# A change to a kernel

A Trainium2 kernel in raw Bass. Each change is traced through the code before it is run; then its result is given, and at the end why.

## The inputs

From the reference program:

~~~python
D_MODEL = 1024
BATCH = 1
SEQ = 512
DEPTH = 2
N_MIXERS = 2
MEM_LEN = 256
EPS = 1e-6
HG_HEADS = 8
HG_DIM = D_MODEL // HG_HEADS
HG_WIDTH = HG_HEADS * HG_DIM
HG_CHUNK = 64
GM_CHUNK = 128
GM_GROUPS = 8
GM_WIDTH = 2 * D_MODEL
GM_GROUP_DIM = GM_WIDTH // GM_GROUPS
XA_HEADS = 4
XA_DIM = D_MODEL // XA_HEADS
XA_WIDTH = XA_HEADS * XA_DIM
D_FF = 2816
N_HGRN = (DEPTH + 1) // 2
N_GMLP = DEPTH // 2
HG_IN = 4 * HG_WIDTH + XA_WIDTH
GM_IN = 2 * GM_WIDTH + XA_WIDTH
kernel_name = "hybrid_hgrn2_gmlp_memory_macaron"
_drawn_inputs = setup_inputs
def setup_inputs(seed: int = 0) -> dict:
    key = jax.random.key(seed)
    ks = iter(jax.random.split(key, 32))
    def nrm(shape, scale):
        return jax.random.normal(next(ks), shape, jnp.float32) * scale
    def gain(shape):
        return 1.0 + nrm(shape, 0.05)
    return {
        "x": nrm((BATCH, SEQ, D_MODEL), 1.0),
        "mem": nrm((BATCH, MEM_LEN, D_MODEL), 1.0),
        "mem_norm": gain((D_MODEL,)),
        "lb_logits": nrm((DEPTH + 1, HG_WIDTH), 0.1),
        "ffn1_norm": gain((DEPTH, D_MODEL)),
        "ffn1_w_in": nrm((DEPTH, D_MODEL, 2 * D_FF), D_MODEL ** -0.5),
        "ffn1_w_out": nrm((DEPTH, D_FF, D_MODEL), D_FF ** -0.5),
        "mix_norm": gain((DEPTH, D_MODEL)),
        "mem_w_kv": nrm((DEPTH, D_MODEL, 2 * XA_WIDTH), D_MODEL ** -0.5),
        "hgrn_w_in": nrm((N_HGRN, D_MODEL, HG_IN), D_MODEL ** -0.5),
        "hgrn_gnorm": gain((N_HGRN, HG_DIM)),
        "hgrn_w_out": nrm((N_HGRN, HG_WIDTH + XA_WIDTH, D_MODEL), (HG_WIDTH + XA_WIDTH) ** -0.5),
        "gmlp_w_in": nrm((N_GMLP, D_MODEL, GM_IN), D_MODEL ** -0.5),
        "gmlp_ln_g": gain((N_GMLP, GM_WIDTH)),
        "gmlp_ln_b": nrm((N_GMLP, GM_WIDTH), 0.02),
        "gmlp_w_s": nrm((N_GMLP, GM_GROUPS, GM_CHUNK, GM_CHUNK), GM_CHUNK ** -0.5),
        "gmlp_b_s": 1.0 + nrm((N_GMLP, GM_GROUPS, GM_CHUNK), 0.1),
        "gmlp_w_out": nrm((N_GMLP, GM_WIDTH + XA_WIDTH, D_MODEL), (GM_WIDTH + XA_WIDTH) ** -0.5),
        "ffn2_norm": gain((DEPTH, D_MODEL)),
        "ffn2_w_in": nrm((DEPTH, D_MODEL, 2 * D_FF), D_MODEL ** -0.5),
        "ffn2_w_out": nrm((DEPTH, D_FF, D_MODEL), D_FF ** -0.5),
        "final_norm": gain((D_MODEL,)),
    }
def setup_inputs(seed=0):
    import zlib
    import numpy as np
    out = dict(_drawn_inputs(seed))
    spreads = {}
    factors = {'mem_norm': 8.0,
     'lb_logits': 49.357,
     'gmlp_ln_g': 18.53,
     'gmlp_ln_b': 46.871,
     'hgrn_gnorm': 5.54,
     'gmlp_b_s': 6.622,
     'ffn2_norm': 6.035}
    for name, (base, spread) in spreads.items():
        noise = np.random.default_rng([zlib.crc32(name.encode()), seed]).standard_normal(out[name].shape)
        drawn = base * np.exp(spread * noise) if base else spread * noise
        out[name] = __import__('jax').numpy.asarray(drawn.astype(out[name].dtype))
    for name, factor in factors.items():
        out[name] = (out[name] * factor).astype(out[name].dtype)
    return out
~~~

## The kernel

This version passes the check below. Parts that the changes do not touch are left out, as marked.

~~~python
from contextlib import ExitStack
import numpy as np
import concourse.bass as bass
from concourse import mybir
from concourse.alu_op_type import AluOpType as ALU
F32 = mybir.dt.float32
F32R = mybir.dt.float32r
I32 = mybir.dt.int32
ACT = mybir.ActivationFunctionType
AX_X = mybir.AxisListType.X
P = 128
EPS = 1e-6
D = 1024
DB = D // P
T = 512
MEM = 256
MB = MEM // P
# ... lines 18 to 28 left out
KU = 8
LANES = 4
VECTORS = (("mem_norm", DB), ("ffn1_norm", 2 * DB), ("mix_norm", 2 * DB), ("ffn2_norm", 2 * DB),
           ("final_norm", DB), ("lb_logits", 3 * DB), ("hgrn_gnorm", 1), ("gmlp_ln_g", GB), ("gmlp_ln_b", GB))
ROWS = {}
_at = 0
for _name, _n in VECTORS:
    ROWS[_name] = _at
    _at += _n
NROWS = _at
# ... lines 39 to 50 left out
def hybrid_trunk(nc, a, out):
# ... lines 52 to 59 left out
    def blocks_of(w):
        return w.rearrange("(kb p) c -> p kb c", p=P)
# ... lines 62 to 69 left out
    GAINS = [ROWS["ffn1_norm"], ROWS["mix_norm"], ROWS["ffn2_norm"],
             ROWS["ffn1_norm"] + DB, ROWS["mix_norm"] + DB, ROWS["ffn2_norm"] + DB, ROWS["final_norm"]]
    k_scratch = nc.dram_tensor("k_scratch", (16, P, MEM), F32).ap()
    v_scratch = nc.dram_tensor("v_scratch", (16, P, MEM), F32).ap()
    KV_QUADS = ("k", "k", "v", "v", "k", "k", "v", "v")
    def kv_turn_of(it):
        return KV_QUADS[:it].count(KV_QUADS[it])
    with ExitStack() as ctx:
        def sb(name, shape, dt=F32):
            return ctx.enter_context(nc.sbuf_tensor(name, shape, dt))
        sems = {}
        def sem(name):
            if name not in sems:
                sems[name] = ctx.enter_context(nc.semaphore(name))
            return sems[name]
        x = sb("x", [P, DB, T])
# ... lines 86 to 89 left out
        ident = sb("ident", [P, P])
        ones = sb("ones", [P, P])
        vecs = sb("vecs", [P, NROWS])
# ... lines 93 to 97 left out
        q_row = sb("q_row", [P, P])
        small = sb("small", [P, 96])
        with nc.sbuf_tensor("h_hi", [P, DB, T], F32R) as h_hi, nc.sbuf_tensor("h_lo", [P, DB, T], F32R) as h_lo:
            pass
        out_rows = sb("out_rows", [P, 2 * DB, T])[:, 0:DB, :].rearrange("p b t -> p (b t)").rearrange(
            "p (tb c) -> p tb c", tb=TB)
        with nc.sbuf_tensor("act_hi", [P, 24, T], F32R) as act_hi, nc.sbuf_tensor("act_lo", [P, 24, T], F32R) as act_lo:
            pass
        work = sb("work", [P, 48, T])
        acc = [ctx.enter_context(nc.psum_tensor(f"acc{i}", [P, T], F32)) for i in range(LANES)]
        mix = [ctx.enter_context(nc.psum_tensor(f"mix{i}", [P, T], F32)) for i in range(4)]
        sq_sum, sq_one = sq[:, 0, :], sq[:, 1, :]
# ... lines 110 to 116 stand in the diff
        def f32(ap):
            return ap.bitcast(F32)
        def loop(eng, lo, hi, body):
            if hi - lo == 1:
                body(lo)
            else:
                with eng.Fori(lo, hi) as it:
                    body(it)
        def stand_alone(eng):
            eng.sem_inc(sem("wait_passed"), 1)
        def ahead(q, j):
            return (q, j + 2) if j + 2 < LANES else (q + 1, j - 2)
# ... lines 129 to 141 left out
        class Attention:
            def __init__(self, layer, phase, kv_at, tmp_at):
                self.layer, self.ph = layer, phase
                self.kT = work[:, kv_at:kv_at + 4, :].rearrange("p b (k m) -> p (b k) m", k=2)
                self.v = work[:, kv_at + 4:kv_at + 8, :].rearrange("p h (mb c) -> p h mb c", mb=MB)
                self.qT = work[:, tmp_at:tmp_at + 4, :]
                self.p = work[:, tmp_at + 4:tmp_at + 6, :].rearrange("p b (k m) -> p (b k) m", k=2)
                self.pT = work[:, tmp_at + 6:tmp_at + 8, :]
            def load(self, pool):
# ... lines 151 to 154 left out
                b = DB * self.layer
                pool.dma_start(self.kT, k_scratch[b:b + DB].rearrange("b p m -> p b m")).then_inc(sem("kv_loaded"), 16)
                pool.dma_start(self.v.rearrange("p h mb c -> p (h mb) c"),
                               v_scratch[b:b + DB].rearrange("b p c -> p b c")).then_inc(sem("kv_loaded"), 16)
            def tensor(self, pe, s):
                if s % 2 == 0 and 0 <= (s - 4) // 2 < XH and s >= 4:
# ... lines 161 to 163 left out
                    for dv in range(2):
                        for mb in range(MB):
                            m = pe.matmul(mix[2 + dv][:], self.v[:, h, mb, dv * P:(dv + 1) * P], self.pT[:, mb, :],
                                          start=(mb == 0), stop=(mb == MB - 1))
                    m.then_inc(sem("pv_done"), 1)
                if s % 2 == 0 and s >= 2 and (s - 2) // 2 < XH:
# ... lines 170 to 176 left out
                    for tb in range(TB):
                        for d in range(2):
                            m = pe.matmul(mix[tb // 2][:, (tb % 2) * MEM:(tb % 2 + 1) * MEM],
# ... lines 180 to 182 left out
                if s % 2 == 1 and s >= 3 and (s - 3) // 2 < XH:
# ... lines 184 to 188 left out
                    for mb in range(MB):
                        for tb in range(TB):
                            m = pe.transpose(mix[2 + mb][:, tb * P:(tb + 1) * P],
                                             self.p[:, tb, mb * P:(mb + 1) * P], ident[:])
                    m.then_inc(sem("p_turned"), 1)
            def vector(self, dve, s):
                if 1 <= s <= 2 * XH:
# ... lines 196 to 199 left out
                    dve.tensor_tensor(self.qT[:, u % 4, :], acc[u % LANES][:], rstd[:], ALU.mult).then_inc(acc_read, 1)
                if s % 2 == 1 and s >= 3 and (s - 3) // 2 < XH:
# ... lines 202 to 204 left out
                    for b in range(2):
                        dve.tensor_reduce(mx[:, 2 * b:2 * b + 2], mix[b][:].rearrange("p (k m) -> p k m", k=2), AX_X,
                                          ALU.max).then_inc(sem("max_done"), 1)
                    dve.wait_ge(sem("max_done"), 2 * (n + 1))
                    dve.tensor_scalar(neg, mx, -XSCALE, None, ALU.mult).then_inc(sem("neg_max_ready"), 1)
                if s % 2 == 1 and s >= 5 and (s - 5) // 2 < XH:
                    h = (s - 5) // 2
                    n = XH * self.layer + h
                    for dv in range(2):
                        b = 16 + 2 * h + dv
                        dve.wait_ge(sem("o_mem_hi"), 2 * n + dv + 1)
                        dve.tensor_tensor(act_lo[:, b, :], mix[2 + dv][:], f32(act_hi[:, b, :]),
                                          ALU.subtract).then_inc(sem("o_mem_lo"), 1)
                if s % 2 == 1 and s >= 3 and (s - 3) // 2 < XH:
# ... lines 219 to 222 left out
                    for tb in range(TB):
                        dve.tensor_scalar(self.p[:, tb, :], self.p[:, tb, :], inv[:, tb:tb + 1], None,
                                          ALU.mult).then_inc(sem("p_ready"), 1)
            def scalar(self, act, s):
                if s % 2 == 1 and s >= 5 and (s - 5) // 2 < XH:
# ... lines 228 to 230 left out
                    for dv in range(2):
                        act.activation(act_hi[:, 16 + 2 * h + dv, :], mix[2 + dv][:],
                                       ACT.Copy).then_inc(sem("o_mem_hi"), 1)
# ... lines 234 to 243 left out
                if s % 2 == 0 and s >= 4 and (s - 4) // 2 < XH:
# ... lines 245 to 249 left out
                    for mb in range(MB):
                        act.activation(self.pT[:, mb, :], mix[2 + mb][:], ACT.Copy).then_inc(sem("pT_ready"), 1)
        class Hgrn:
# ... lines 253 to 263 left out
            def tensor(self, pe, h, j, finish):
# ... lines 265 to 307 left out
                if j == 3:
                    pe.wait_ge(sem("o_squared"), n + 1)
                    pe.matmul(mix[2][:], ones[:], tmp[:, 4, :], start=True, stop=True).then_inc(sem("oss_done"), 1)
            def unit_of(self, h, j):
                return LANES * (self.ph.q0 + 2 + h) + j
            def vector(self, dve, h, j, own, mixer, finish):
                n = h - 1
                if j == 0:
                    if mixer:
                        dve.wait_ge(sem("khat_ready"), n + 1)
                        dve.wait_ge(unit_done, self.unit_of(h, 0))
                        dve.tensor_tensor(tmp[:, 2, :], acc[3][:], rstd[:], ALU.mult).then_inc(acc_read, 1)
                    if finish:
                        dve.wait_ge(sem("o_rstd"), n)
                        dve.scalar_tensor_tensor(tmp[:, 5, :], mix[1][:], vecs[:, ROWS["hgrn_gnorm"]:ROWS["hgrn_gnorm"] + 1],
                                                 tmp[:, 5, :], ALU.mult, ALU.mult).then_inc(sem("o_scaled"), 1)
                    if own:
# ... lines 325 to 327 left out
                        dve.tensor_tensor(tmp[:, 0, :], acc[0][:], rstd[:], ALU.mult).then_inc(acc_read, 1)
                    if mixer:
# ... lines 330 to 333 left out
                        dve.copy_predicated(self.a_m, self.mask, mix[2][:]).then_inc(sem("a_masked"), 1)
                    if finish:
                        dve.wait_ge(sem("o_hi"), n)
                        dve.tensor_tensor(act_lo[:, h - 2, :], tmp[:, 4, :], f32(act_hi[:, h - 2, :]),
                                          ALU.subtract).then_inc(sem("o_lo"), 1)
                if j == 2:
                    if own:
# ... lines 341 to 343 left out
                        dve.tensor_tensor(tmp[:, 2, :], acc[1][:], rstd[:], ALU.mult).then_inc(acc_read, 1)
                    if mixer:
                        dve.wait_ge(sem("kv_done"), n + 1)
                        for c in range(NCH - 1):
# ... lines 348 to 351 left out
                            else:
                                dve.wait_ge(sem("state_done"), (NCH - 1) * n + c)
                                dve.scalar_tensor_tensor(dst, self.state[:, P * (c - 1):P * c], self.decay[:, c:c + 1],
                                                         kv_c, ALU.mult, ALU.add).then_inc(sem("state_done"), 1)
# ... lines 356 to 362 left out
                if j == 3 and own:
                    dve.wait_ge(unit_done, self.unit_of(h, 3))
                    dve.tensor_tensor(self.vT, acc[2][:], rstd[:], ALU.mult).then_inc(acc_read, 1)
# ... lines 366 to 370 left out
                    dve.tensor_tensor(tmp[:, 2, :].rearrange("p (c t) -> p c t", t=CHUNK),
                                      b3[:, :, CHUNK - 1:CHUNK].to_broadcast([P, NCH, CHUNK]), b3,
                                      ALU.subtract).then_inc(sem("rest_ready"), 1)
# ... lines 374 to 379 left out
            def scalar(self, act, h, j, own, mixer, finish):
                n = h - 1
                g_at = self.ph.g0 + 2 * XH + LANES * h
                if j == 0:
                    if finish:
                        act.wait_ge(sem("oss_done"), n)
                        act.activation(tmp[:, 5, :], mix[2][:], ACT.Ln, bias=small[:, 40:41],
                                       scale=1.0 / P).then_inc(sem("o_log"), 1)
                        act.wait_ge(sem("o_log"), n)
                        act.activation(tmp[:, 5, :], tmp[:, 5, :], ACT.Exp, scale=-0.5).then_inc(sem("o_rstd"), 1)
                    if mixer:
                        act.wait_ge(acc_read, g_at)
                        act.activation(tmp[:, 3, :], tmp[:, 2, :], ACT.Exp, scale=-1.0).then_inc(sem("g_exp"), 1)
                        act.wait_ge(sem("g_exp"), n + 1)
                        act.activation(tmp[:, 3, :], tmp[:, 3, :], ACT.Identity, bias=ones[:, 0:1]).then_inc(sem("g_den"), 1)
                    if own:
                        act.wait_ge(acc_read, g_at + 1)
                        act.activation(tmp[:, 1, :], tmp[:, 0, :], ACT.Exp, scale=-1.0).then_inc(sem("q_exp"), 1)
                        act.wait_ge(sem("q_exp"), h + 1)
                        act.activation(tmp[:, 1, :], tmp[:, 1, :], ACT.Identity, bias=ones[:, 0:1]).then_inc(sem("q_den"), 1)
                    if mixer:
                        act.wait_ge(sem("v_turned"), n + 1)
                        act.activation(self.v_t, mix[3][:], ACT.Copy).then_inc(sem("v_t_ready"), 1)
                        act.wait_ge(sem("khat_turned"), n + 1)
                        act.activation(self.khat_t, mix[0][:], ACT.Copy).then_inc(sem("khat_t_ready"), 1)
                    if finish:
                        act.wait_ge(sem("o_gated"), n)
                        act.activation(act_hi[:, h - 2, :], tmp[:, 4, :], ACT.Copy).then_inc(sem("o_hi"), 1)
                if j == 2 and own:
                    act.wait_ge(acc_read, g_at + 2)
                    act.activation(tmp[:, 3, :], tmp[:, 2, :], ACT.Exp, scale=-1.0).then_inc(sem("f_exp"), 1)
# ... lines 411 to 414 left out
                if j == 3:
                    if mixer:
# ... lines 417 to 419 left out
                        act.activation(tmp[:, 4, :], mix[1][:], ACT.Square).then_inc(sem("o_squared"), 1)
                    if own:
                        act.wait_ge(sem("b_ready"), h + 1)
                        act.activation(self.eb, self.b, ACT.Exp).then_inc(sem("eb_ready"), 1)
                        act.activation(self.enb, self.b, ACT.Exp, scale=-1.0).then_inc(sem("enb_ready"), 1)
                        act.wait_ge(sem("rest_ready"), h + 1)
                        act.activation(tmp[:, 2, :], tmp[:, 2, :], ACT.Exp).then_inc(sem("rest_exp"), 1)
            def pool(self, pool, h, j, own, mixer, finish):
                n = h - 1
                if j == 0:
                    if finish:
                        pool.wait_ge(sem("g_ready"), n)
                        pool.wait_ge(sem("o_scaled"), n)
                        pool.tensor_tensor(tmp[:, 4, :], tmp[:, 5, :], self.sg, ALU.mult).then_inc(sem("o_gated"), 1)
                    if mixer:
# ... lines 435 to 437 left out
                        pool.tensor_tensor(self.sg, tmp[:, 2, :], tmp[:, 3, :], ALU.mult).then_inc(sem("g_ready"), 1)
                if j == 2 and own:
                    pool.wait_ge(sem("f_ready"), h + 1)
                    stand_alone(pool)
                    pool.tensor_scalar(self.k, tmp[:, 3, :], -1.0, 1.0, ALU.mult, ALU.add).then_inc(sem("k_ready"), 1)
                if j == 3 and own:
# ... lines 444 to 447 left out
                    pool.tensor_tensor(self.kinv, self.k, self.enb, ALU.mult).then_inc(sem("qdec_ready"), 1)
                    pool.wait_ge(sem("rest_exp"), h + 1)
                    pool.tensor_tensor(self.khat, self.k, tmp[:, 2, :], ALU.mult).then_inc(sem("khat_ready"), 1)
                    pool.wait_ge(sem("q_sig"), h + 1)
                    pool.tensor_tensor(self.q, tmp[:, 0, :], tmp[:, 1, :], ALU.mult).then_inc(sem("q_ready"), 1)
                    pool.wait_ge(sem("q_ready"), h + 1)
                    pool.tensor_tensor(self.qdec, self.q, self.eb, ALU.mult).then_inc(sem("qdec_ready"), 1)
        class Gmlp:
# ... lines 456 to 483 left out
            def setup_vector(self, dve, s):
                if s == 2:
                    dve.wait_ge(sem("ws_turned"), 1)
                    for b in range(2):
                        dve.tensor_copy(pair[:, b, :], mix[b][:]).then_inc(sem("wt_ready"), 1)
                if s == 3:
                    dve.wait_ge(sem("row_sums_done"), 1)
                    for b in range(2):
                        dve.tensor_copy(sq[:, b, :], mix[2 + b][:]).then_inc(sem("row_sums_ready"), 1)
# ... lines 493 to 503 left out
            def v_vector(self, dve, it, j, first=False):
                c = LANES * it + j
                if not (first and j == 0):
# ... lines 507 to 510 left out
                    dve.tensor_tensor(tmp[:, b, :], acc[(j - 1) % LANES][:], rstd[:], ALU.mult).then_inc(acc_read, 1)
# ... lines 512 to 526 left out
            def v_scalar(self, act, it, j, first=False):
                c = LANES * it + j
                if not (first and j < 2):
                    act.wait_ge(sem("v_blk_turned"), c - 1)
                    act.activation(work[:, c - 2, :], mix[(j - 2) % 2][:], ACT.Copy).then_inc(sem("v_stored"), 1)
# ... lines 532 to 535 left out
            def u_vector(self, dve, it, j):
# ... lines 537 to 542 left out
                dve.tensor_tensor(tmp[:, j % 2, :], acc[j][:], rstd[:], ALU.mult).then_inc(acc_read, 1)
            def u_scalar(self, act, it, j):
                c = LANES * it + j
                act.wait_ge(acc_read, self.ph.g0 + 2 * XH + GB + c + 1)
                act.activation(work[:, 24 + c, :], tmp[:, j % 2, :], ACT.Gelu).then_inc(sem("u_ready"), 1)
            def norm_vector(self, dve, bt, j):
# ... lines 549 to 553 left out
                for n in range(TB):
                    dve.tensor_scalar(tmp[:, 2 + j % 2, P * n:P * (n + 1)], work[:, m, P * n:P * (n + 1)],
                                      self.mean_var[:, n, 0:1], self.v_rstd[:, n:n + 1], ALU.subtract,
                                      ALU.mult).then_inc(sem("v_normed"), 1)
# ... lines 558 to 566 left out
            def mix_vector(self, dve, bt, j):
# ... lines 568 to 572 left out
                dve.scalar_tensor_tensor(q_row[:], self.row_sums[:, g, :], vecs[:, bass.ds(ROWS["gmlp_ln_b"] + m, 1)],
                                         bs_all[:, g, :], ALU.mult, ALU.add).then_inc(sem("q_row_ready"), 1)
# ... lines 575 to 577 left out
                dve.scalar_tensor_tensor(t.rearrange("p (n t) -> p n t", n=TB),
# ... lines 579 to 581 left out
                                         ALU.mult, ALU.add).then_inc(sem("mixed_ready"), 1)
            def rest_vector(self, dve, bt, j):
                m, t = LANES * bt + j, tmp[:, 4 + j % 2, :]
                dve.wait_ge(sem("mix_hi"), m + 1)
                dve.tensor_tensor(act_lo[:, m, :], t, f32(act_hi[:, m, :]), ALU.subtract).then_inc(sem("mix_lo"), 1)
            def mix_pool(self, pool, bt, j):
# ... lines 588 to 591 left out
                pool.tensor_tensor(t, t, work[:, 24 + m, :], ALU.mult).then_inc(sem("mix_prod"), 1)
            def mix_scalar(self, act, bt, j):
                m = LANES * bt + j
                act.wait_ge(sem("mix_prod"), m + 1)
                act.activation(act_hi[:, m, :], tmp[:, 4 + j % 2, :], ACT.Copy).then_inc(sem("mix_hi"), 1)
        v_stats_sb = sb("v_stats_sb", [P, TB, 4, 6])
        in_phases = [i for i, (kind, _) in enumerate(phases) if kind.endswith("_in")]
# ... lines 599 to 606 left out
        def _(sp):
            for mb in range(MB):
                sp.dma_start(mem_raw[:, mb, :], a["mem"][0, mb * P:(mb + 1) * P, :]).then_inc(sem(f"mem_loaded{mb}"), 16)
# ... lines 610 to 616 left out
            for it, kind in enumerate(KV_QUADS):
                w, turn = kv_w[it // 4], kv_turn_of(it) % 2
                for j in range(LANES):
# ... lines 620 to 623 left out
                    else:
# ... lines 625 to 627 left out
                        sp.dma_start(raw[:, j].rearrange("p (k z) c -> p k (z c)", z=2),
                                     w[:, 4 * kh:4 * kh + 4, DB * P + MEM * head:DB * P + MEM * (head + 1)]
                                     ).then_inc(w_loaded[j], 16)
            n_ffn = 0
            for kind, ph in phases:
# ... lines 633 to 638 left out
                elif kind == "hgrn_in":
                    w = hgrn_w[0]
                    def body(it):
                        for j in range(LANES):
                            load(ph.q0 + it, j, w[:, :, cols(4 * DB + LANES * it + j)])
                    loop(sp, 0, 2, body)
                    def body(h):
                        for j in range(LANES):
                            load(ph.q0 + 2 + h, j, w[:, :, cols(DB * j + h)])
# ... lines 648 to 655 left out
                else:
                    w = (ffn_w[n_ffn] if kind == "ffn_out" else hgrn_w if kind == "hgrn_out" else gmlp_w)[1]
                    rows = OUT_ROWS[kind]
                    def body(it):
                        for r, (w0, _, nkb) in enumerate(rows):
                            for g in range(LANES):
                                load(ph.q0 + len(rows) * it + r, g, w[:, w0:w0 + nkb, cols(LANES * it + g)], nkb)
                    loop(sp, 0, 2, body)
                    n_ffn += kind == "ffn_out"
            out_v = out[0].rearrange("(tb p) c -> p tb c", p=P)
            for tb in range(TB):
                sp.wait_ge(sem("rows_by_vector" if tb % 2 == 0 else "rows_by_scalar"), tb // 2 + 1)
                sp.dma_start(out_v[:, tb, :], out_rows[:, tb, :]).then_inc(sem("stored"), 16)
            sp.wait_ge(sem("stored"), 16 * TB)
# ... lines 670 to 684 stand in the diff
                    pe.matmul(acc[3][:, mb * P:(mb + 1) * P], tmp[:, 5, mb * P:(mb + 1) * P], ident[:], start=True,
                              stop=True)
                pe.wait_ge(sem("rows_loaded"), 16 * (len(VECTORS) - 1))
                pe.transpose(acc[3][:, MEM:MEM + NROWS], vec_rows[0:NROWS, :],
                             ident[0:NROWS, 0:NROWS]).then_inc(sem("vecs_turned"), 1)
            def turn_x(u):
                if u == 0:
                    pe.wait_ge(sem("x_loaded"), 16)
                if u >= 2:
                    pe.wait_ge(sem("x_ready"), u - 1)
                for tb in range(TB):
                    m = pe.transpose(mix[2 + u % 2][:, tb * P:(tb + 1) * P], x_raw[:, tb, u * P:(u + 1) * P], ident[:])
                m.then_inc(sem("x_turned"), 1)
            def unit(q, j, operands, bank, start, stop, each=None):
                pe.wait_ge(w_lo_ready, LANES * q + j + 1)
                last = len(operands) - 1
                for i, (hi, lo) in enumerate(operands):
                    if each:
                        each(i)
                    pe.matmul(bank, w_hi[:, j, i, :], hi, start=(start and i == 0), stop=False)
                    pe.matmul(bank, w_hi[:, j, i, :], lo, start=False, stop=False)
                    m = pe.matmul(bank, w_lo[:, j, i, :], hi, start=False, stop=(stop and i == last))
# ... lines 707 to 713 stand in the diff
                    if first and j == 2:
                        pe.wait_ge(sem("vecs_ready"), 1)
                    if first and j == 3:
                        pe.wait_ge(sem("vecs_ready"), 2)
                    if not first:
                        if KV_QUADS[it - 1] == "k":
                            pe.wait_ge(acc_read, LANES * turn + j - 3)
                        else:
                            pe.wait_ge(sem("v_staged"), LANES * kv_turn_of(it - 1) + j + 1)
                    unit(it, j, mem_parts, acc[j][:, 0:MEM], True, True, mem_block if first and j == 0 else None)
                    if first and j == 1:
# ... lines 725 to 727 left out
            def v_quad(it):
                for j in range(LANES):
# ... lines 730 to 738 left out
                    for kk in range(4):
                        k = 4 * kh + kk
                        for mb in range(MB):
                            bank, toks = acc[2 * p + mb][:, 0:MEM], slice(mb * P, (mb + 1) * P)
                            pe.matmul(bank, mem_hi[:, k, toks], top[:, kk, :], start=(k == 0), stop=False)
                            pe.matmul(bank, mem_hi[:, k, toks], rest[:, kk, :], start=False, stop=False)
                            m = pe.matmul(bank, mem_lo[:, k, toks], top[:, kk, :], start=False, stop=(k == DB - 1))
# ... lines 746 to 748 left out
            h_parts = [(h_hi[:, k, :], h_lo[:, k, :]) for k in range(DB)]
            def in_unit(ph, s, it, j, first=False):
                def each(i):
                    pe.wait_ge(h_lo_ready, DB * s + i + 1)
# ... lines 753 to 755 left out
                unit(ph.q0 + it, j, h_parts, acc[j][:], True, True, each if first and j == 0 else None)
                if first and j == 0:
                    pe.wait_ge(sq_sum_ready, DB * (s + 1))
                    pe.matmul(mix[3][:], ones[:], sq_sum, start=True, stop=True).then_inc(ss_done, 1)
            s = n_ffn = 0
            for i, (kind, ph) in enumerate(phases):
# ... lines 762 to 801 left out
                else:
                    rows = OUT_ROWS[kind]
                    def body(it, beside=None):
                        for r, (_, a0, nkb) in enumerate(rows):
                            parts = [(act_hi[:, a0 + k, :], act_lo[:, a0 + k, :]) for k in range(nkb)]
                            for g in range(LANES):
# ... lines 808 to 818 left out
                                unit(ph.q0 + len(rows) * it + r, g, parts, acc[g][:], r == 0, r == len(rows) - 1,
# ... lines 820 to 824 left out
                    def turn_out(it, g):
                        for gg in ([g - 1] if g else []) + ([g] if g == LANES - 1 else []):
                            m_ = LANES * it + gg
                            pe.wait_ge(xg_ready, DB * s + m_ + 1)
                            for tb in range(TB):
                                m = pe.transpose(mix[gg][:, tb * P:(tb + 1) * P], tmp[:, 4 + gg % 2, tb * P:(tb + 1) * P],
                                                 ident[:])
# ... lines 832 to 848 left out
                        n_ffn += 1
                    continue
            pe.wait_ge(sq_sum_ready, DB * (s + 1))
            pe.wait_ge(acc_read, Phase.group)
            for tb in range(TB):
                m = pe.matmul(acc[0][:, tb:tb + 1], sq_sum[:, tb * P:(tb + 1) * P], ones[:, 0:1], start=True, stop=True)
            m.then_inc(ss_done, 1)
        @block.vector
        def _(dve):
            def lo(q, j, nkb=KU):
                dve.wait_ge(w_hi_ready, LANES * q + j + 1)
                dve.tensor_tensor(w_lo[:, j, 0:nkb], raw[:, j, 0:nkb], f32(w_hi[:, j, 0:nkb]), ALU.subtract).then_inc(w_lo_ready, 1)
# ... lines 861 to 881 stand in the diff
            dve.tensor_scalar(mss, mss, 1.0 / D, EPS, ALU.mult, ALU.add).then_inc(sem("mem_var"), 1)
            dve.wait_ge(sem("mem_std"), 1)
            dve.reciprocal(mss, mss).then_inc(sem("mem_rstd"), 1)
            dve.wait_ge(sem("mem_rstd"), 1)
            for mb in range(MB):
                dve.tensor_scalar(tmp[:, 5, mb * P:(mb + 1) * P], ones[:], mss[:, mb:mb + 1], None,
                                  ALU.mult).then_inc(sem("mem_rstd_wide"), 1)
            lo(0, 2)
            dve.wait_ge(sem("vecs_turned"), 2)
            dve.tensor_copy(rstd[:, 0:MEM], acc[3][:, 0:MEM]).then_inc(sem("mem_rstd_ready"), 1)
            dve.tensor_copy(vecs[:], acc[3][:, MEM:MEM + NROWS]).then_inc(sem("vecs_ready"), 1)
            dve.wait_ge(sem("mem_rstd_ready"), 1)
            def take_x(u):
                dve.wait_ge(sem("x_turned"), u + 1)
                dve.tensor_copy(x[:, u, :], mix[2 + u % 2][:]).then_inc(sem("x_ready"), 1)
            def lower_bounds():
                lg = [vecs[:, ROWS["lb_logits"] + DB * i:ROWS["lb_logits"] + DB * (i + 1)] for i in range(3)]
# ... lines 899 to 903 left out
                for i in range(3):
                    dve.tensor_tensor(e[i], lg[i], top, ALU.subtract).then_inc(sem("lb_shifted"), 1)
# ... lines 906 to 912 left out
                dve.tensor_tensor(small[:, 24:32], e[0], top, ALU.mult).then_inc(sem("lb_step"), 1)
                dve.wait_ge(sem("lb_step"), 6)
                dve.tensor_scalar(small[:, 32:40], small[:, 24:32], -1.0, 1.0, ALU.mult, ALU.add).then_inc(sem("lb_step"), 1)
                dve.wait_ge(sem("lb_step"), 7)
            def gained(s, m_, t):
                g = GAINS[s] + m_
                dve.tensor_scalar(t, x[:, m_, :], vecs[:, bass.ds(g, 1)], None, ALU.mult).then_inc(xg_ready, 1)
            def h_rest(s, m_, t):
                dve.wait_ge(h_hi_ready, DB * s + m_ + 1)
                dve.tensor_tensor(h_lo[:, m_, :], t, f32(h_hi[:, m_, :]), ALU.subtract).then_inc(h_lo_ready, 1)
            def kv_quad(it):
                first, turn = it == 0, kv_turn_of(it)
                def take(j):
                    if KV_QUADS[it] == "k":
# ... lines 927 to 929 left out
                        dve.tensor_tensor(tmp[:, j, 0:MEM], acc[j][:, 0:MEM], rstd[:, 0:MEM], ALU.mult).then_inc(acc_read, 1)
                    if it < 2:
                        take_x(LANES * it + j)
                for j in range(LANES):
                    if first and j == 1:
                        lo(0, 3)
# ... lines 936 to 944 left out
                    if not (first and j < 2):
                        lo(*ahead(it, j))
# ... lines 947 to 951 left out
            def norm_stats(s):
                dve.wait_ge(ss_done, s + 1)
                dve.tensor_scalar(rstd[:], mix[3][:], 1.0 / D, EPS, ALU.mult, ALU.add).then_inc(var_ready, 1)
# ... lines 955 to 958 left out
            for i, (kind, ph) in enumerate(phases):
                if kind == "ffn_in":
# ... lines 961 to 964 left out
                    def body(it, first=False):
                        f0 = FB * n_ffn + 2 * it
                        def gate(j):
                            dve.wait_ge(unit_done, LANES * (ph.q0 + it) + j + 1)
                            dve.tensor_tensor(tmp[:, j, :], acc[j][:], rstd[:], ALU.mult).then_inc(acc_read, 1)
                        def up(j):
# ... lines 971 to 973 left out
                            dve.tensor_tensor(tmp[:, j, :], tmp[:, j, :], tmp[:, j - 1, :], ALU.mult).then_inc(prod_done, 1)
                        def rest(j):
                            f = 2 * it + j // 2
                            dve.wait_ge(act_hi_ready, f0 + j // 2 + 1)
                            dve.tensor_tensor(act_lo[:, f, :], tmp[:, j, :], f32(act_hi[:, f, :]),
                                              ALU.subtract).then_inc(act_lo_ready, 1)
# ... lines 980 to 1008 left out
                elif kind == "gmlp_in":
# ... lines 1010 to 1033 left out
                    def u_body(it, first=False):
                        for j in range(LANES):
# ... lines 1036 to 1042 left out
                            lo(*ahead(ph.q0 + 6 + it, j))
# ... lines 1044 to 1049 left out
                else:
                    rows = OUT_ROWS[kind]
                    nr = len(rows)
                    scale = 0.5 if kind == "ffn_out" else 1.0
                    s += 1
                    final = s == len(in_phases)
                    def body(it, beside=None, last=False):
                        def take(g):
                            m_, t = LANES * it + g, tmp[:, 4 + g % 2, :]
                            dve.wait_ge(unit_done, LANES * (ph.q0 + nr * it + nr - 1) + g + 1)
                            dve.scalar_tensor_tensor(x[:, m_, :], acc[g][:], scale, x[:, m_, :], ALU.mult,
# ... lines 1061 to 1067 left out
                        for r in range(nr):
                            for g in range(LANES):
# ... lines 1070 to 1073 left out
                                if not (last and r == nr - 1 and g >= 2):
                                    lo(*ahead(ph.q0 + nr * it + r, g), blocks_ahead(kind, r, g))
# ... lines 1076 to 1108 left out
            dve.tensor_scalar(fin, acc[0][:, 0:TB], 1.0 / D, EPS, ALU.mult, ALU.add).then_inc(var_ready, 1)
            dve.wait_ge(std_ready, s + 1)
            dve.reciprocal(fin, fin).then_inc(rstd_ready, 1)
            dve.wait_ge(rstd_ready, s + 1)
            dve.wait_ge(sem("out_staged"), DB)
            for tb in (0, 2):
                dve.tensor_scalar(out_rows[:, tb, :], out_rows[:, tb, :], fin[:, tb:tb + 1], None,
                                  ALU.mult).then_inc(sem("rows_by_vector"), 1)
        @block.scalar
        def _(act):
            act.dma_start(vec_rows[0:DB, :], a["mem_norm"].rearrange("(r c) -> r c", c=P)).then_inc(sem("gain_loaded"), 16)
            act.preload_act_table(ACT.Sqrt)
            def hi(q, j, nkb=KU):
# ... lines 1122 to 1131 stand in the diff
                act.activation(mem_junk, mem_raw[:, mb, :], ACT.Square,
                               accum_out=small[:, 60 + mb:61 + mb]).then_inc(sem("mem_squared"), 1)
                act.wait_ge(sem("mem_squared"), mb + 1)
            act.wait_ge(sem("mem_var"), 1)
            act.activation(small[:, 60:62], small[:, 60:62], ACT.Sqrt).then_inc(sem("mem_std"), 1)
            def h_top(s, m_, t):
                act.wait_ge(xg_ready, DB * s + m_ + 1)
                act.activation(h_hi[:, m_, :], t, ACT.Copy).then_inc(h_hi_ready, 1)
            def take_v(it, p):
                turn = kv_turn_of(it)
                act.wait_ge(unit_done, LANES * it + 2 * p + 2)
                for mb in range(MB):
                    at = 2 * p + mb
                    if turn:
                        act.wait_ge(sem(f"mv_stored{at}"), 16 * turn)
                    act.activation(tmp[:, at, MEM:2 * MEM], acc[at][:, 0:MEM], ACT.Copy,
                                   scale=small[:, 60 + mb:61 + mb]).then_inc(sem("v_staged"), 1)
# ... lines 1149 to 1169 left out
            for i, (kind, ph) in enumerate(phases):
                if kind == "ffn_in":
                    def body(it, first=False):
# ... lines 1173 to 1176 left out
                        def top(j):
                            act.wait_ge(prod_done, f0 + j // 2 + 1)
                            act.activation(act_hi[:, 2 * it + j // 2, :], tmp[:, j, :], ACT.Copy).then_inc(act_hi_ready, 1)
# ... lines 1180 to 1207 left out
                elif kind == "gmlp_in":
# ... lines 1209 to 1221 left out
                    for j in range(LANES):
                        if j == 0:
                            gm.v_scalar(act, 4, 0)
                        else:
                            if j == 1:
                                act.wait_ge(sem("v_blk_turned"), GB)
                                act.activation(work[:, GB - 1, :], mix[1][:], ACT.Copy).then_inc(sem("v_stored"), 1)
# ... lines 1229 to 1246 left out
                else:
# ... lines 1248 to 1250 left out
                    def body(it, beside=None, last=False):
                        def take(g):
# ... lines 1253 to 1255 left out
                            else:
                                act.wait_ge(sem("out_turned"), m_ + 1)
                                act.activation(out_rows[:, :, m_ * P:(m_ + 1) * P],
                                               mix[g][:].rearrange("p (tb c) -> p tb c", tb=TB),
                                               ACT.Copy).then_inc(sem("out_staged"), 1)
# ... lines 1261 to 1302 left out
            for tb in (1, 3):
                act.activation(out_rows[:, tb, :], out_rows[:, tb, :], ACT.Copy,
                               scale=fin[:, tb:tb + 1]).then_inc(sem("rows_by_scalar"), 1)
        @block.gpsimd
        def _(pool):
            pool.memset(ident[:], 0.0).then_inc(sem("consts"), 1)
# ... lines 1309 to 1332 left out
            def squares(s, m_, source, count):
                pool.wait_ge(source, count)
                if not (type(m_) is int and m_ == 0 and s == 0):
                    pool.wait_ge(sq_sum_ready, DB * s + m_)
                pool.tensor_tensor(sq_one, x[:, m_, :], x[:, m_, :], ALU.mult).then_inc(sq_ready, 1)
                pool.wait_ge(sq_ready, DB * s + m_ + 1)
                pool.tensor_tensor(sq_sum, sq_sum, sq_one, ALU.add).then_inc(sq_sum_ready, 1)
            def store_k(it, j):
# ... lines 1341 to 1343 left out
                pool.dma_start(k_scratch[n], tmp[:, j, 0:MEM]).then_inc(sem(f"k_stored{j}"), 16)
            def store_v(it, j):
# ... lines 1346 to 1348 left out
                pool.dma_start(v_scratch[n], tmp[:, j, MEM:2 * MEM]).then_inc(sem(f"mv_stored{j}"), 16)
# ... lines 1350 to 1413 left out
~~~

## The check

Each version is built for the chip and then run in the instruction-level simulator with its race detector on. The run must end, and the outputs must be finite and agree with the reference within bounds. A version can fail by a data race, a semaphore race, a deadlock, NaN or inf, wrong values, a read of memory that it has not written, or a refusal by the build. The simulator fills memory that was never written with NaN and refuses most reads of bytes that still belong to an earlier tile. The race detector takes semaphore waits and drains, with what follows from them, as order. Queue order serves between TensorE's matmuls and transposes, except in the row-tile case below; on another engine it does not order a compute instruction's write after an earlier compute instruction's read, whatever the distance. It also counts as data races, when nothing orders them, two engines on one PSUM bank and 32-partition quadrant, reads included; two matmuls from different row tiles of one tiling mode into one bank and quadrant; and two Pool instructions in which different Q7 cores both read or both write the same 16 partitions, the cores being counted from each operand's start partition. A wait on an engine's compute instruction covers its earlier compute instructions. Most reads of SBUF or PSUM bytes last written under another tensor's name are refused, padding included.

## Change 1, to the kernel above

~~~diff
--- before.py
+++ after.py
@@ -110,7 +110,6 @@
         mem_hi = act_hi[:, 0:4, :].rearrange("p b (k m) -> p (b k) m", k=2)
         mem_lo = act_lo[:, 0:4, :].rearrange("p b (k m) -> p (b k) m", k=2)
         mem_raw = work[:, 40:44, :].rearrange("p b t -> p (b t)").rearrange("p (mb c) -> p mb c", mb=MB)
-        mem_g = work[:, 44:48, :].rearrange("p b (k m) -> p (b k) m", k=2)
         mem_junk = work[:, 36:38, :].rearrange("p b t -> p (b t)")
         x_raw = work[:, 16:24, :].rearrange("p b t -> p (b t)").rearrange("p (tb c) -> p tb c", tb=TB)
         vec_rows = work[:, 38, 0:P]
@@ -670,15 +669,20 @@
         @block.tensor
         def _(pe):
             pe.wait_ge(sem("consts"), 4)
+            def keep_busy(count):
+                for _ in range(count):
+                    pe.matmul(acc[1][:, MEM:MEM + P], ident[:], ident[:], start=True, stop=True)
+            keep_busy(7)
             for mb in range(MB):
                 pe.wait_ge(sem(f"mem_loaded{mb}"), 16)
-                for kb in range(DB):
-                    m = pe.transpose(mix[kb // 2][:, (kb % 2) * MEM + mb * P:(kb % 2) * MEM + (mb + 1) * P],
+                for kb in (0, 4, 1, 5, 2, 6, 3, 7):
+                    m = pe.transpose(mix[kb % 4][:, (kb // 4) * MEM + mb * P:(kb // 4) * MEM + (mb + 1) * P],
                                      mem_raw[:, mb, kb * P:(kb + 1) * P], ident[:])
-                    if mb == MB - 1 and kb % 2:
+                    if mb == MB - 1 and kb >= 4:
                         m.then_inc(sem("mem_turned"), 1)
             pe.wait_ge(sem("gain_loaded"), 16)
             pe.transpose(acc[2][:, 0:DB], vec_rows[0:DB, :], ident[0:DB, 0:DB]).then_inc(sem("vecs_turned"), 1)
+            keep_busy(8)
             def turn_vectors():
                 pe.wait_ge(sem("mem_rstd_wide"), MB)
                 for mb in range(MB):
@@ -707,7 +711,7 @@
                 m.then_inc(unit_done, 1)
             mem_parts = [(mem_hi[:, k, :], mem_lo[:, k, :]) for k in range(DB)]
             def mem_block(k):
-                pe.wait_ge(sem("mem_lo_ready"), k // 2 + 1)
+                pe.wait_ge(sem("mem_lo_ready"), k + 1)
             def k_quad(it):
                 turn, first = kv_turn_of(it), it == 0
                 for j in range(LANES):
@@ -861,21 +865,13 @@
             dve.wait_ge(sem("vecs_turned"), 1)
             dve.tensor_copy(vecs[:, 0:DB], acc[2][:, 0:DB]).then_inc(sem("vecs_ready"), 1)
             dve.wait_ge(sem("vecs_ready"), 1)
-            def mem_rest(n):
-                pr = slice(2 * n, 2 * n + 2)
-                dve.wait_ge(sem("mem_hi_ready"), n + 1)
-                dve.tensor_tensor(mem_lo[:, pr, :], mem_g[:, pr, :], f32(mem_hi[:, pr, :]),
-                                  ALU.subtract).then_inc(sem("mem_lo_ready"), 1)
+            lo(0, 0)
             for kb in range(DB):
-                dve.wait_ge(sem("mem_turned"), kb // 2 + 1)
                 g = ROWS["mem_norm"] + kb
-                dve.tensor_scalar(mem_g[:, kb, :], mix[kb // 2][:, (kb % 2) * MEM:(kb % 2 + 1) * MEM], vecs[:, g:g + 1],
-                                  None, ALU.mult).then_inc(sem("mem_gained"), 1)
-                if kb == 3:
-                    lo(0, 0)
-                    mem_rest(0)
-            for n in range(1, DB // 2):
-                mem_rest(n)
+                dve.wait_ge(sem("mem_hi_ready"), kb + 1)
+                dve.scalar_tensor_tensor(mem_lo[:, kb, :], mix[kb % 4][:, (kb // 4) * MEM:(kb // 4 + 1) * MEM],
+                                         vecs[:, g:g + 1], f32(mem_hi[:, kb, :]), ALU.mult,
+                                         ALU.subtract).then_inc(sem("mem_lo_ready"), 1)
             lo(0, 1)
             mss = small[:, 60:62]
             dve.wait_ge(sem("mem_squared"), MB)
@@ -1122,10 +1118,14 @@
                 act.wait_ge(w_loaded[j], 16 * (q + 1))
                 act.activation(w_hi[:, j, 0:nkb], raw[:, j, 0:nkb], ACT.Copy).then_inc(w_hi_ready, 1)
             hi(0, 0)
-            for n in range(DB // 2):
-                pr = slice(2 * n, 2 * n + 2)
-                act.wait_ge(sem("mem_gained"), 2 * n + 2)
-                act.activation(mem_hi[:, pr, :], mem_g[:, pr, :], ACT.Copy).then_inc(sem("mem_hi_ready"), 1)
+            act.wait_ge(sem("vecs_ready"), 1)
+            for kb in range(DB):
+                g = ROWS["mem_norm"] + kb
+                act.wait_ge(sem("mem_turned"), min(kb, 3) + 1)
+                if kb >= 4:
+                    act.wait_ge(sem("mem_lo_ready"), kb - 3)
+                act.activation(mem_hi[:, kb, :], mix[kb % 4][:, (kb // 4) * MEM:(kb // 4 + 1) * MEM], ACT.Copy,
+                               scale=vecs[:, g:g + 1]).then_inc(sem("mem_hi_ready"), 1)
             hi(0, 1)
             for mb in range(MB):
                 act.wait_ge(sem(f"mem_loaded{mb}"), 16)
~~~

### Trace

1. The hunks in order.
   - Hunk 1 drops the view `mem_g` (work blocks 44 to 47).
   - Hunk 2 adds `keep_busy`, matmuls of `ident` into `acc[1][:, 256:384]`, 7 before the mem transposes and 8 after the gain transpose. It also moves the transpose of block kb to `mix[kb % 4]`, columns `(kb // 4) * 256 + mb * 128`, with the order 0,4,1,5,2,6,3,7.
   - Hunk 3 makes `mem_block(k)` wait for `mem_lo_ready` k+1.
   - Hunk 4 puts `lo(0, 0)` first on VectorE and replaces the gain and subtract with one `scalar_tensor_tensor` per block from PSUM.
   - Hunk 5 makes ScalarE write `mem_hi` from PSUM with `scale=vecs[:, g:g + 1]`, waiting on `vecs_ready`, `mem_turned` and `mem_lo_ready`.

2. Hunk 1. The removed view had one writer, the old gain pass, and two readers, the old ScalarE Copy and `mem_rest`. All three go in this diff. The semaphore `mem_gained` loses its increments, and its only printed wait, `act.wait_ge(sem("mem_gained"), 2 * n + 2)`, goes too. Whether a left-out line waits on it or names `mem_g` cannot be seen, and the lines marked as untouched are not guessed at.

3. Hunk 2, `keep_busy`. Are the operands there? `pe.wait_ge(sem("consts"), 4)` stands before the first call, and the transposes that follow it read the same `ident`. The output is 128 fp32 columns at byte 1024 of a 2 KiB bank, so it ends at byte 1536, inside one bank.
   Does another engine touch `acc[1]` meanwhile? VectorE first reads `acc[1][:, 0:MEM]` in `take(1)`, a K-quad result that comes after `unit(0, 1)`. VectorE's read during the second burst is `acc[2][:, 0:DB]`, another bank.

4. Does the burst spoil accumulation bits? Each has `start=True`, and `unit(0, 1)` also begins with `start and i == 0`, clearing the whole bank's bits again, as the Trainium skill's PSUM page states for `first_mm`. No group is open in `acc[1]` when either burst runs: the first precedes everything and the second precedes `unit(0, 0)`, which writes `acc[0]`. No printed line reads columns 256 to 383 before a full-width unit rewrites them. TensorE writes from one full-height row tile are in queue order.

5. Hunk 2, the transposes by hand.
   - At mb=0, kb=0 goes to mix[0] columns 0:128, kb=4 to mix[0] 256:384, kb=1 to mix[1] 0:128, and kb=7 to mix[3] 256:384.
   - At mb=1 the same go to 128:256 and 384:512.

   A block therefore occupies `(kb // 4) * MEM` to `+ 256` of `mix[kb % 4]`, the slice both readers name. Increments occur at mb=1 for kb 4, 5, 6, 7, giving 1, 2, 3, 4. At value 1 both blocks of mix[0] are whole and TensorE moves to mix[1]; at 2 mix[1] is whole. MATMULs complete in program order, so value n means banks 0..n-1 are finished and not written again in this stage.

6. ScalarE waits on `mem_turned` for `min(kb, 3) + 1`: kb=0 needs 1 and reads mix[0], kb=1 needs 2 and reads mix[1], kb=3 needs 4 and reads mix[3], kb=4..7 need 4. TensorE is thus always out of the bank being read. The order 0,4,1,5 is what makes value 1 enough for bank 0.

7. Can ScalarE and VectorE meet in one bank? This is the sharpest place, since reads against reads count.
   - For kb=0, ScalarE reads mix[0] and increments `mem_hi_ready` to 1. VectorE waits for `mem_hi_ready` 1 before its read, so that pair is ordered.
   - ScalarE's next read of mix[0] is kb=4, after `act.wait_ge(sem("mem_lo_ready"), kb - 3)`, that is 1, which VectorE's kb=0 instruction sets.
   - kb=5 waits 2 for mix[1], kb=7 waits 4 for mix[3], whose VectorE read was kb=3, the fourth increment.
   - VectorE at kb=4 waits for hi 5, after ScalarE's kb=4 read, and ScalarE returns to that bank no more here.

   Every bank alternates ScalarE, VectorE, ScalarE, VectorE with a wait at each change.

8. VectorE lost its own `mem_turned` wait. `mem_hi_ready` kb+1 comes from a ScalarE instruction that followed that wait, so TensorE's write is ordered through it.

9. Deadlock? ScalarE runs `hi(0, 0)`, then waits for `vecs_ready` 1. That comes from VectorE's copy, which waits for `vecs_turned` 1, from TensorE after the mem transposes and `gain_loaded`; ScalarE starts that DMA as its first instruction. VectorE then runs `lo(0, 0)`, which needs `w_hi_ready` 1 from `hi(0, 0)`, already past. Then VectorE kb=0 needs hi 1, and ScalarE kb=4 needs lo 1. ScalarE runs four blocks ahead at most and VectorE none, so nothing closes a cycle. TensorE's `unit(0, 0)` needs `w_lo_ready` 1 and then `mem_lo_ready` 1 through 8, and exactly 8 increments are made.

10. Hunk 3. Each `mem_block(k)` waits k+1, which covers block k of `mem_lo`, and of `mem_hi` through VectorE's wait. After k=7 TensorE has seen all eight. Does TensorE overwrite mix[2] or mix[3] with `turn_x` too early? Its call sites are left out, but the printed hook after a unit in `k_quad` comes past `unit(0, 0)`, whose last wait is 8. All reads of mix have ended by then: VectorE's by that semaphore, ScalarE's through it.

11. Hunk 4, legality and value. `scalar_tensor_tensor` takes one PSUM tensor, a [P,1] pointer scalar and one SBUF tensor, the form already used with `mix[1][:]` in Hgrn. It computes (m·g) − hi, and hi is the rounded m·g from ScalarE, so hi + lo restores m·g. The output `mem_lo` has the same type as before. All operands start at partition 0.

12. Hunk 5, legality. `ACT.Copy` with a [P,1] `scale` from PSUM is what `take_v` does. `vecs[:, 0:8]` is written by VectorE before `vecs_ready` 1. A later whole write, `dve.tensor_copy(vecs[:], ...)`, could race with ScalarE's new scale reads. VectorE passed `mem_hi_ready` 8 in its loop before that, which closes it. Against VectorE's own scalar reads, the wait on `mem_rstd`, set by a later VectorE instruction, covers them.

13. Semaphore races: `vecs_ready`, `mem_lo_ready` and `mem_hi_ready` each have one incrementing engine in the printed lines, so a wait has a single meaning. `lo(0, 0)` before `lo(0, 1)` keeps the `w_lo_ready` order.

14. Weighing: no fault was found in the printed lines. The riskiest access is ScalarE's kb ≥ 4 read of a bank that VectorE still reads for kb−4, and `act.wait_ge(sem("mem_lo_ready"), kb - 3)` closes it. What remains is a left-out line depending on `mem_gained` or on the old count of `mem_lo_ready`. The forecast is a pass.

Verdict before the run: it passes the check (chance of passing: 91 in 100).

### Result

The version passed the check. It also gave the right result on a Trainium2 chip.

## Why change 1 passed

A near version failed with a data race:

~~~text
PsumBankConflict: PSUM bank conflict (core 0): DVE READ(mix0) and the earlier Activation READ(mix0) both use PSUM bank 4, partitions 0-31, and nothing orders them: the earlier instruction is Activation instruction #4 and engine DVE is only synchronized with Activation instructions through #3.
Prior Instruction I-10518 : ACT Activation wait:S[mem_turned]>=1 out=[dt.float32r@act_hi_set+256:[[12288, 128], [1, 256]]] in=[dt.float32@mix0_set+256:[[512, 128], [1, 256]], 0, dt.float32@vecs_set+1:[[121, 128], [1, 1]], 0] func=ActivationFunctionType.Copy  update:S[mem_hi_ready]++1
[cut]
~~~

From that version to this one:

~~~diff
--- before.py
+++ after.py
@@ -676,8 +676,8 @@
             for mb in range(MB):
                 pe.wait_ge(sem(f"mem_loaded{mb}"), 16)
-                for kb in range(DB):
-                    m = pe.transpose(mix[kb // 2][:, (kb % 2) * MEM + mb * P:(kb % 2) * MEM + (mb + 1) * P],
+                for kb in (0, 4, 1, 5, 2, 6, 3, 7):
+                    m = pe.transpose(mix[kb % 4][:, (kb // 4) * MEM + mb * P:(kb // 4) * MEM + (mb + 1) * P],
                                      mem_raw[:, mb, kb * P:(kb + 1) * P], ident[:])
-                    if mb == MB - 1 and kb % 2:
+                    if mb == MB - 1 and kb >= 4:
                         m.then_inc(sem("mem_turned"), 1)
             pe.wait_ge(sem("gain_loaded"), 16)
@@ -870,5 +870,5 @@
                 g = ROWS["mem_norm"] + kb
                 dve.wait_ge(sem("mem_hi_ready"), kb + 1)
-                dve.scalar_tensor_tensor(mem_lo[:, kb, :], mix[kb // 2][:, (kb % 2) * MEM:(kb % 2 + 1) * MEM],
+                dve.scalar_tensor_tensor(mem_lo[:, kb, :], mix[kb % 4][:, (kb // 4) * MEM:(kb // 4 + 1) * MEM],
                                          vecs[:, g:g + 1], f32(mem_hi[:, kb, :]), ALU.mult,
                                          ALU.subtract).then_inc(sem("mem_lo_ready"), 1)
@@ -1122,6 +1122,8 @@
             for kb in range(DB):
                 g = ROWS["mem_norm"] + kb
-                act.wait_ge(sem("mem_turned"), kb // 2 + 1)
-                act.activation(mem_hi[:, kb, :], mix[kb // 2][:, (kb % 2) * MEM:(kb % 2 + 1) * MEM], ACT.Copy,
+                act.wait_ge(sem("mem_turned"), min(kb, 3) + 1)
+                if kb >= 4:
+                    act.wait_ge(sem("mem_lo_ready"), kb - 3)
+                act.activation(mem_hi[:, kb, :], mix[kb % 4][:, (kb // 4) * MEM:(kb // 4 + 1) * MEM], ACT.Copy,
                                scale=vecs[:, g:g + 1]).then_inc(sem("mem_hi_ready"), 1)
             hi(0, 1)
~~~

The risk is ScalarE and VectorE reading one PSUM bank at once. Each block of `mem` is now read from PSUM twice, first by ScalarE for `mem_hi`, then by VectorE for `mem_lo`. Each of four banks holds two blocks.

The near version kept blocks 0 and 1 in `mix[kb // 2]`, so both lay in `mix0`. VectorE's read of block 0 waited only for `mem_hi_ready` 1. ScalarE went straight on to block 1, since its wait `kb // 2 + 1` was still 1. The message shows that read: `mem_turned>=1`, `mix0_set+256`, `vecs_set+1`, as Activation instruction #4, while VectorE was synchronized only through #3.

This version places block kb in `mix[kb % 4]`, so four consecutive ScalarE reads use four banks. A bank returns only at kb 4 to 7, where `act.wait_ge(sem("mem_lo_ready"), kb - 3)` waits for VectorE's read of block kb-4. VectorE's second read waits for `mem_hi_ready` kb+1. The increment sits on the `kb >= 4` transpose of the last `mb`, the last write to its bank, so `min(kb, 3) + 1` is enough for TensorE to have finished the bank. The order 0, 4, 1, 5, 2, 6, 3, 7 only moves the first increments earlier in TensorE's stream.

The rule comes from the message and the PSUM page: two engines on one bank and quadrant collide, reads against reads included.

The trace in hindsight. The forecast was right. Step 7 decided it: it walked each bank through ScalarE, VectorE, ScalarE, VectorE and named the wait at each change; the near version lacked the one that holds ScalarE back for VectorE. Recounting steps 5 and 6 gives the same columns and the same `mem_turned` values. The last sentence of step 6 is false: in the order 0 to 7 the increment at kb=4 would also follow both blocks of `mix[0]`, so value 1 is enough because of where the increment stands, not because of the order. Step 2 left open an unseen use of `mem_gained` or `mem_g`, and step 14 an unseen dependence on the old count of `mem_lo_ready`; the pass settles both. Step 10 rested partly on left-out call sites of `turn_x`; its ordering argument, through `mem_lo_ready` 8, holds for any call after `unit(0, 0)`.

To carry over. When two engines each read the same PSUM blocks in turn, list the bank of every successive block and check that the leading engine cannot enter a bank the trailing one still reads. A wait on one of the leader's blocks covers that block and the earlier ones, not the next.
